# A change to a kernel

A Trainium2 kernel in Tile for eight cores. Each change is traced through the code before it is run; then its result is given, and at the end why.

## The inputs

From the reference program:

~~~python
D_MODEL = 2048
BATCH = 1
SEQ = 512
DEPTH = 1
HEAD_DIM = 64
N_Q_HEADS = 16
N_KV_HEADS = 2
Q_PER_KV = N_Q_HEADS // N_KV_HEADS
ATTN_WIDTH = N_Q_HEADS * HEAD_DIM
KV_WIDTH = N_KV_HEADS * HEAD_DIM
WINDOW = 128
BLOCK = 128
ROPE_THETA = 10000.0
CONV_WIDTH = D_MODEL - ATTN_WIDTH
CONV_GROUPS = CONV_WIDTH // HEAD_DIM
SHORT_CONV_K = 3
MIX_WIDTH = ATTN_WIDTH + CONV_WIDTH
IN_WIDTH = ATTN_WIDTH + 2 * KV_WIDTH + 3 * CONV_WIDTH
D_FF = 5632
FFN_CONV_K = 3
LN_EPS = 1e-5
DEEPNORM_ALPHA = (2 * DEPTH) ** 0.25
DEEPNORM_BETA = (8 * DEPTH) ** -0.25
NEG_INF = -1e30
kernel_name = "hymba_swa_sink_shortconv_convffn_deepnorm"
_drawn_inputs = setup_float32
def setup_float32(seed: int = 0) -> dict:
    key = jax.random.key(0)
    ks = jax.random.split(key, 12)
    f32 = jnp.float32
    x = jax.random.normal(ks[0], (BATCH, SEQ, D_MODEL), f32)
    w_in = jax.random.normal(ks[1], (DEPTH, D_MODEL, IN_WIDTH), f32) * D_MODEL ** -0.5
    attn_sinks = jax.random.normal(ks[2], (DEPTH, N_Q_HEADS), f32) * 0.5
    short_conv_w = jax.random.normal(ks[3], (DEPTH, SHORT_CONV_K, CONV_WIDTH), f32) * SHORT_CONV_K ** -0.5
    w_out = jax.random.normal(ks[4], (DEPTH, MIX_WIDTH, D_MODEL), f32) * (MIX_WIDTH ** -0.5 * DEEPNORM_BETA)
    ln1_g = 1.0 + 0.02 * jax.random.normal(ks[5], (DEPTH, D_MODEL), f32)
    ln1_b = 0.02 * jax.random.normal(ks[6], (DEPTH, D_MODEL), f32)
    ffn_w_up = jax.random.normal(ks[7], (DEPTH, D_MODEL, 2 * D_FF), f32) * D_MODEL ** -0.5
    ffn_conv_w = jax.random.normal(ks[8], (DEPTH, FFN_CONV_K, 2 * D_FF), f32) * FFN_CONV_K ** -0.5
    ffn_w_down = jax.random.normal(ks[9], (DEPTH, D_FF, D_MODEL), f32) * (D_FF ** -0.5 * DEEPNORM_BETA)
    ln2_g = 1.0 + 0.02 * jax.random.normal(ks[10], (DEPTH, D_MODEL), f32)
    ln2_b = 0.02 * jax.random.normal(ks[11], (DEPTH, D_MODEL), f32)
    return {"x": x, "w_in": w_in, "attn_sinks": attn_sinks, "short_conv_w": short_conv_w,
            "w_out": w_out, "ln1_g": ln1_g, "ln1_b": ln1_b, "ffn_w_up": ffn_w_up,
            "ffn_conv_w": ffn_conv_w, "ffn_w_down": ffn_w_down, "ln2_g": ln2_g, "ln2_b": ln2_b}
def setup_float32(seed=0):
    import zlib
    import numpy as np
    out = dict(_drawn_inputs(seed))
    spreads = {}
    factors = {'attn_sinks': 22.813, 'ln2_g': 8.208, 'ln2_b': 8.33}
    for name, (base, spread) in spreads.items():
        noise = np.random.default_rng([zlib.crc32(name.encode()), seed]).standard_normal(out[name].shape)
        drawn = base * np.exp(spread * noise) if base else spread * noise
        out[name] = __import__('jax').numpy.asarray(drawn.astype(out[name].dtype))
    for name, factor in factors.items():
        out[name] = (out[name] * factor).astype(out[name].dtype)
    return out
def setup_inputs():
    return {k: jnp.asarray(v).astype(jnp.bfloat16) for k, v in setup_float32(0).items()}
~~~

## The kernel

This version passes the check below.

~~~python
import numpy as np
import ml_dtypes
from concourse import bass, mybir
BF = mybir.dt.bfloat16
F32 = mybir.dt.float32
OP = mybir.AluOpType
AF = mybir.ActivationFunctionType
ALL = ("core_a", "core_b", "hbm")
ALPHA = 2.0 ** 0.25
EPS = 1e-5
NEG = -1e30
H = 256
def input_shard_spec():
    return {
        "w_out": (None, None, ALL),
        "ffn_w_down": (None, None, ALL),
        "short_conv_w": (None, None, ALL),
        "attn_sinks": (None, ALL),
    }
def _constants():
    mats = np.zeros((128, 4, 128), np.float32)
    mats[:, 0, :] = np.eye(128)
    for b in (0, 64):
        for i in range(32):
            mats[b + 32 + i, 1, b + i] = -1.0
            mats[b + i, 1, b + 32 + i] = 1.0
    for i in range(64):
        mats[i, 2, i] = 1.0
        mats[i, 2, 64 + i] = 1.0
    for b in (0, 64):
        for i in range(32):
            mats[32 + i, 3, b + i] = -1.0
            mats[i, 3, b + 32 + i] = 1.0
    inv = 10000.0 ** (-np.arange(32, dtype=np.float64) / 32)
    ang = np.arange(512, dtype=np.float64)[None, :] * inv[:, None]
    trig = np.stack([np.tile(np.cos(ang), (4, 1)), np.tile(np.sin(ang), (4, 1))], 1)
    return mats.astype(ml_dtypes.bfloat16), trig.astype(np.float32).astype(ml_dtypes.bfloat16)
def kernel(tc, ins, outs):
    nc = tc.nc
    PE, V, A, G, SP = nc.tensor, nc.vector, nc.scalar, nc.gpsimd, nc.sync
    x, w_in, w_up, w_dn = ins["x"], ins["w_in"], ins["ffn_w_up"], ins["ffn_w_down"]
    cw = ins["ffn_conv_w"]
    out = outs[0]
    mats_np, trig_np = _constants()
    mats_d = nc.inline_tensor(mats_np, name="c_mats")
    trig_d = nc.inline_tensor(trig_np, name="c_trig")
    from contextlib import ExitStack
    with ExitStack() as es:
        pp = es.enter_context(tc.sbuf_pool(name="pp", bufs=1))
        wp = es.enter_context(tc.sbuf_pool(name="wp", bufs=1))
        tp = es.enter_context(tc.sbuf_pool(name="tp", bufs=2))
        ps = es.enter_context(tc.psum_pool(name="ps", bufs=8))
        KB = 1024
        def bank(shape, dt, name):
            return ps.tile(shape, dt, tag="b", name=name)
        xin = wp.tile([128, 4, 2048], BF, name="xin", offset=0)
        xT = wp.tile([128, 16, 512], BF, name="xT", offset=16 * KB)
        wi = [wp.tile([128, 16, 128], BF, name=f"wi{i}", offset=(32 + 4 * i) * KB) for i in range(5)]
        HW = H + 2
        hR = [[wp.tile([128, 8, HW], BF, name=f"hR{h}{j}", offset=52 * KB + (2 * h + j) * 4160) for j in range(2)] for h in range(2)]
        mR = [pp.tile([128, 8 * 130], F32, name=f"mR{i}") for i in range(4)]
        mRv = [[mR[h * 2 + p][:].bitcast(BF)[:, 0 : 8 * H].rearrange("p (r f) -> p r f", r=8) for p in range(2)] for h in range(2)]
        oRf = [t[:].rearrange("p (r f) -> p r f", r=8) for t in mR]
        oRv = [t[:].bitcast(BF).rearrange("p (r f) -> p r f", r=8) for t in mR]
        aR = [[pp.tile([128, 8, H], BF, name=f"aR{h}{j}") for j in range(5)] for h in range(2)]
        aH = [pp.tile([64, 8, H], BF, name=f"aH{h}") for h in range(2)]
        aHc = [pp.tile([128, 4, H], BF, name=f"aHc{h}") for h in range(2)]
        sR = [pp.tile([128, 8, 4], F32, name=f"sR{h}") for h in range(2)]
        recv = [m for m in mR] + [t for r in hR for t in r] + [t for r in aR for t in r] + aH + sR
        mats = pp.tile([128, 4, 128], BF, name="mats")
        trig = pp.tile([128, 2, 512], BF, name="trig")
        mask = pp.tile([128, 3, 256], BF, name="mask")
        wo = pp.tile([128, 16, 256], BF, name="wo")
        wuA = [pp.tile([128, 16, 256], BF, name=f"wuA{s}") for s in range(2)]
        KB0 = 9
        wuB0 = pp.tile([128, KB0, 960], BF, name="wuB0")
        xoT = pp.tile([128, 2, 512], BF, name="xoT")
        xoG = pp.tile([128, 2, 512], BF, name="xoG")
        vrows = pp.tile([128, 128], BF, name="vrows")
        vec = pp.tile([128, 72], F32, name="vec")
        gown = pp.tile([128, 4], F32, name="gown")
        sink = pp.tile([128, 2], F32, name="sink")
        sinkb = pp.tile([128, 2], BF, name="sinkb")
        kr = pp.tile([128, 640], BF, name="kr")
        vtok = pp.tile([128, 4, 64], BF, name="vtok")
        chs = pp.tile([128, 514], BF, name="chs")
        ones = pp.tile([128, 128], BF, name="ones")
        mhalf = pp.tile([128, 2], F32, name="mhalf")
        stc = pp.tile([128, 11, 2], F32, name="stc")
        pid = SP.partition_id()
        pidv = V.partition_id()
        pida = A.partition_id()
        ident = mats[:, 0, :]
        es.enter_context(tc.manual_schedule(engines={mybir.EngineType.PE, mybir.EngineType.Pool, mybir.EngineType.SP}))
        def after(d, e):
            tc.add_manual_dep(d.ins, e.ins.name, mybir.DependencyInfo(mybir.DependencyClass.Sync, mybir.DependencyReason.DATA), reason="pace")
        paced = []
        def pace(o, i):
            d = SP.dma_start(out=o, in_=i)
            if len(paced) >= 3:
                after(d, paced[-3])
            paced.append(d)
            return d
        SP.dma_start(out=mats[:], in_=mats_d[:, :, :])
        SP.dma_start(out=xin[:, 0, :], in_=x[0, 0:128, :])
        SP.dma_start(out=xin[:, 1, :], in_=x[0, 128:256, :])
        def load_wi(i, cols):
            o = 0
            for c0, n in cols:
                SP.dma_start(out=wi[i][:, :, o : o + n], in_=w_in[0, :, bass.ds(c0, n)].rearrange("(k p) f -> p k f", p=128))
                o += n
        load_wi(0, [((pid // 4) * 64 + 1024, 64), ((pid // 4) * 64 + 1152, 64)])
        SP.dma_start(out=xin[:, 2, :], in_=x[0, 256:384, :])
        SP.dma_start(out=xin[:, 3, :], in_=x[0, 384:512, :])
        SP.dma_start(out=trig[:], in_=trig_d[:, :, :])
        load_wi(1, [(pid * 128, 128)])
        V.memset(vrows[:], 0.0)
        cw3 = cw[0, :, :].rearrange("t (s f) -> t s f", s=2)
        SP.dma_start(out=sinkb[:], in_=ins["attn_sinks"][0, :].partition_broadcast(128))
        for t in range(3):
            for s in range(2):
                SP.dma_start(out=vrows[t * 11 + s * 5 : t * 11 + s * 5 + 5, :], in_=cw[0, t, bass.ds(pid * 704 + 5632 * s, 640)].rearrange("(c f) -> c f", c=5))
        SP.dma_start(out=vrows[65:68, :], in_=ins["short_conv_w"][0, :, :])
        SP.dma_start(out=vrows[33:49, :], in_=ins["ln1_g"][0, :].rearrange("(k f) -> k f", f=128))
        load_wi(2, [(pid * 128 + 2304, 128)])
        SP.dma_start(out=vrows[49:65, :], in_=ins["ln1_b"][0, :].rearrange("(k f) -> k f", f=128))
        for t in range(3):
            SP.dma_start(out=vrows[t * 11 + 10 : t * 11 + 11, :].rearrange("t (s f) -> t s f", s=2), in_=cw3[t : t + 1, :, bass.ds(pid * 704 + 640, 64)])
        load_wi(3, [(pid * 128 + 3328, 128)])
        load_wi(4, [(pid * 128 + 1280, 128)])
        for q in range(2):
            pace(wo[:, q * 8 : q * 8 + 8, :], ins["w_out"][0, q * 1024 : q * 1024 + 1024, :].rearrange("(k p) f -> p k f", p=128))
        for q in range(2):
            for s in range(2):
                pace(wuA[s][:, q * 8 : q * 8 + 8, :], w_up[0, q * 1024 : q * 1024 + 1024, bass.ds(pid * 704 + 5632 * s, 256)].rearrange("(k p) f -> p k f", p=128))
        def load_wuB(t, k0, ka, kb):
            for s in range(2):
                pace(t[:, ka - k0 : kb - k0, s * 512 : s * 512 + 448], w_up[0, ka * 128 : kb * 128, bass.ds(pid * 704 + 5632 * s + 256, 448)].rearrange("(k p) f -> p k f", p=128))
        load_wuB(wuB0, 0, 0, 5)
        load_wuB(wuB0, 0, 5, 9)
        V.memset(ones[:], 1.0)
        V.memset(mhalf[:], -0.5)
        V.memset(kr[:, 0:128], 0.0)
        V.memset(chs[:, 0:2], 0.0)
        G.memset(mask[:], 0.0)
        G.memset(mask[:, 0, 0:128], NEG)
        G.affine_select(out=mask[:], in_=mask[:], pattern=[[0, 3], [1, 256]], compare_op=OP.is_gt, fill=NEG, base=0, channel_multiplier=-1)
        G.affine_select(out=mask[:], in_=mask[:], pattern=[[0, 3], [-1, 256]], compare_op=OP.is_ge, fill=NEG, base=128, channel_multiplier=1)
        V.tensor_copy(sink[:], sinkb[:])
        nsem = 4 + 6 + 12 + 4
        cc = es.enter_context(tc.collective(replica_groups=[list(range(8))], shared_outs=[t[:] for t in recv], sems=nsem))
        sem_i = [0]
        def gather(dst, src, acq):
            s = cc.sems[sem_i[0]]
            sem_i[0] += 1
            inc = cc.remote_dma_broadcast_einops(dst, src, remote_sem=s, repeat="R p f -> S p R f")
            cc.wait_inc(s, 16, acquire=[acq])
        def copy_to(eng, o, i):
            if eng is A:
                A.activation(o, i, AF.Copy)
            else:
                V.tensor_copy(o, i)
        def tr_block(tb):
            for g in range(2):
                t = bank([128, 8, 128], BF, f"xt{tb}{g}")
                for j in range(8):
                    kb = g * 8 + j
                    PE.transpose(t[:, j, :], xin[:, tb, kb * 128 : (kb + 1) * 128], ident)
                copy_to((V, A)[g], xT[:, g * 8 : g * 8 + 8, tb * 128 : (tb + 1) * 128], t[:])
        def proj(i, h):
            t = bank([128, H], F32, f"pj{i}{h}")
            for k in range(16):
                PE.matmul(t[:], wi[i][:, k, :], xT[:, k, h * H : (h + 1) * H], start=(k == 0), stop=(k == 15))
            return t
        def cosv(h):
            return trig[:, 0, h * H : (h + 1) * H]
        def sinv(h):
            return trig[:, 1, h * H : (h + 1) * H]
        def kv_post(h, t):
            kvb = tp.tile([128, H], BF, tag="kvb", bufs=1)
            A.activation(kvb[:], t[:], AF.Copy)
            kd = bank([128, 2, H], F32, f"kd{h}")
            PE.matmul(kd[:, 0, :], mats[:, 2, :], kvb[:], start=True, stop=True)
            PE.matmul(kd[:, 1, :], mats[:, 3, :], kvb[:], start=True, stop=True)
            vt = bank([128, 2, 128], BF, f"vt{h}")
            for b in range(2):
                PE.transpose(vt[:, b, :], kvb[:, b * 128 : (b + 1) * 128], ident)
            A.activation(vtok[:, 2 * h : 2 * h + 2, :], vt[:, :, 64:128], AF.Copy)
            t1 = tp.tile([128, H], BF, tag="t1")
            t2 = tp.tile([128, H], BF, tag="t2")
            V.tensor_tensor(t1[:], kd[:, 0, :], cosv(h), op=OP.mult)
            V.tensor_tensor(t2[:], kd[:, 1, :], sinv(h), op=OP.mult)
            V.tensor_tensor(kr[:, 128 + h * H : 128 + (h + 1) * H], t1[:], t2[:], op=OP.add)
        def q_post(h, t):
            qb = tp.tile([128, H], BF, tag="qb")
            A.activation(qb[:], t[:], AF.Copy, scale=0.125)
            qd = bank([128, H], F32, f"qd{h}")
            PE.matmul(qd[:], mats[:, 1, :], qb[:], start=True, stop=True)
            t1 = tp.tile([128, H], BF, tag="t1")
            t2 = tp.tile([128, H], BF, tag="t2")
            qr = tp.tile([128, H], BF, tag="qr")
            V.tensor_tensor(t1[:], qb[:], cosv(h), op=OP.mult)
            V.tensor_tensor(t2[:], qd[:], sinv(h), op=OP.mult)
            V.tensor_tensor(qr[:], t1[:], t2[:], op=OP.add)
            return qr
        def scores(h, qr):
            ss = wp.tile([128, 2, 2, 256], F32, name=f"ss{h}", offset=4 * KB * h)
            mx = tp.tile([128, 4], F32, tag="mx")
            for hd in range(2):
                sp = bank([128, 2, 256], F32, f"sp{h}{hd}")
                for b in range(2):
                    PE.matmul(sp[:, b, :], qr[hd * 64 : hd * 64 + 64, b * 128 : (b + 1) * 128],
                              kr[hd * 64 : hd * 64 + 64, (2 * h + b) * 128 : (2 * h + b) * 128 + 256], start=True, stop=True)
                for b in range(2):
                    V.tensor_tensor_reduce(out=ss[:, hd, b, :], in0=sp[:, b, :], in1=mask[:, h + b if h == 0 else 1, :],
                                           scale=1.0, scalar=sink[:, hd : hd + 1], op0=OP.add, op1=OP.max,
                                           accum_out=mx[:, hd * 2 + b : hd * 2 + b + 1])
            ng = tp.tile([128, 4], F32, tag="ng")
            V.tensor_scalar(ng[:], mx[:], -1.0, None, op0=OP.mult)
            ek = tp.tile([128, 4], F32, tag="ek")
            sm = tp.tile([128, 4], F32, tag="sm")
            pu = wp.tile([128, 4, 256], BF, name=f"pu{h}", offset=(8 + 2 * h) * KB)
            for hd in range(2):
                A.activation(ek[:, 2 * hd : 2 * hd + 2], ng[:, 2 * hd : 2 * hd + 2], AF.Exp, bias=sink[:, hd : hd + 1])
                for b in range(2):
                    u = hd * 2 + b
                    A.activation(pu[:, u, :], ss[:, hd, b, :], AF.Exp, bias=ng[:, u : u + 1], accum_out=sm[:, u : u + 1])
            dn = tp.tile([128, 4], F32, tag="dn")
            V.tensor_tensor(dn[:], sm[:], ek[:], op=OP.add)
            rc = tp.tile([128, 4], F32, tag="rc")
            V.reciprocal(rc[:], dn[:])
            for u in range(4):
                V.tensor_scalar(pu[:, u, :], pu[:, u, :], rc[:, u : u + 1], None, op0=OP.mult)
            return pu
        def ptr(h, pn):
            pT = wp.tile([128, 8, 128], BF, name=f"pT{h}", offset=(12 + 2 * h) * KB)
            t = bank([128, 8, 128], BF, f"pt{h}")
            for u in range(4):
                for kb in range(2):
                    PE.transpose(t[:, u * 2 + kb, :], pn[:, u, kb * 128 : (kb + 1) * 128], ident)
            V.tensor_copy(pT[:, 0:4, :], t[:, 0:4, :])
            A.activation(pT[:, 4:8, :], t[:, 4:8, :], AF.Copy)
            return pT
        def pv(h, pT):
            o = bank([128, H], F32, f"pv{h}")
            for hd in range(2):
                for b in range(2):
                    kbs = [kb for kb in range(2) if 2 * h + b - 1 + kb >= 0]
                    for kb in kbs:
                        PE.matmul(o[hd * 64 : hd * 64 + 64, b * 128 : (b + 1) * 128], vtok[:, 2 * h + b - 1 + kb, :],
                                  pT[:, (hd * 2 + b) * 2 + kb, :], start=(kb == kbs[0]), stop=(kb == kbs[-1]))
            ma = tp.tile([128, H], BF, tag="ma")
            A.activation(ma[:], o[:], AF.Copy)
            gather(mRv[h][0], ma[:], mR[2 * h][:])
        def conv_c(h, t):
            cb = tp.tile([128, H], BF, tag="cb")
            A.activation(cb[:], t[:], AF.Copy)
            return cb
        def conv_h(h, t, cb):
            b0 = h * H
            V.tensor_tensor(chs[:, 2 + b0 : 2 + b0 + H], t[:], cb[:], op=OP.mult)
            y1 = tp.tile([128, H], BF, tag="y1", bufs=3)
            y2 = tp.tile([128, H], BF, tag="y2", bufs=2)
            y3 = tp.tile([128, H], BF, tag="y2", bufs=2)
            V.tensor_scalar(y1[:], chs[:, 2 + b0 : 2 + b0 + H], vec[:, 67:68], None, op0=OP.mult)
            V.scalar_tensor_tensor(y2[:], chs[:, 1 + b0 : 1 + b0 + H], vec[:, 66:67], y1[:], op0=OP.mult, op1=OP.add)
            V.scalar_tensor_tensor(y3[:], chs[:, b0 : b0 + H], vec[:, 65:66], y2[:], op0=OP.mult, op1=OP.add)
            return y3
        def conv_b(h, t, y3):
            mc = tp.tile([128, H], BF, tag="mc", bufs=1)
            V.tensor_tensor(mc[:], t[:], y3[:], op=OP.mult)
            gather(mRv[h][1], mc[:], mR[2 * h + 1][:])
        tr_block(0)
        tr_block(1)
        t = proj(0, 0)
        tr_block(2)
        tr_block(3)
        kv_post(0, t)
        t = proj(0, 1)
        tq0 = proj(1, 0)
        kv_post(1, t)
        tq1 = proj(1, 1)
        qrA = q_post(0, tq0)
        A.activation(xoT[:], xT[:, bass.ds(pida * 2, 2), :], AF.Copy, scale=ALPHA)
        t = proj(2, 0)
        qrB = q_post(1, tq1)
        pnA = scores(0, qrA)
        cbA = conv_c(0, t)
        t = proj(3, 0)
        vp = bank([128, 128], BF, "vp")
        PE.transpose(vp[:], vrows[:], ident)
        V.tensor_copy(vec[:], vp[:, 0:72])
        y3A = conv_h(0, t, cbA)
        pnB = scores(1, qrB)
        t = proj(4, 0)
        conv_b(0, t, y3A)
        t = proj(2, 1)
        pTA = ptr(0, pnA)
        cbB = conv_c(1, t)
        t = proj(3, 1)
        pv(0, pTA)
        y3B = conv_h(1, t, cbB)
        pTB = ptr(1, pnB)
        t = proj(4, 1)
        conv_b(1, t, y3B)
        pv(1, pTB)
        V.tensor_copy(gown[:, 0:2], vec[:, bass.ds(pidv * 2 + 33, 2)])
        V.tensor_copy(gown[:, 2:4], vec[:, bass.ds(pidv * 2 + 49, 2)])
        for j in range(2):
            V.tensor_scalar(xoG[:, j, :], xoT[:, j, :], gown[:, j : j + 1], None, op0=OP.mult)
            for h in range(2):
                V.tensor_scalar(hR[h][j][:, :, H : H + 1], vec[:, 33 + j : 49 : 2].rearrange("p (r o) -> p r o", o=1), -1.0, None, op0=OP.mult)
                V.tensor_copy(hR[h][j][:, :, H + 1 : H + 2], vec[:, 49 + j : 65 : 2].rearrange("p (r o) -> p r o", o=1))
        wuB1 = wp.tile([128, 16 - KB0, 960], BF, name="wuB1", offset=0)
        load_wuB(wuB1, KB0, KB0, 13)
        load_wuB(wuB1, KB0, 13, 16)
        wd = wp.tile([128, 44, 256], BF, name="wd", offset=16 * KB)
        us = [wp.tile([128, 516], BF, name=f"us{c}", offset=16 * KB + 44 * 512 + c * 1056) for c in range(11)]
        x1o = wp.tile([128, 2, 512], BF, name="x1o", offset=50 * KB)
        for c in range(11):
            V.memset(us[c][:, 0:2], 0.0)
        for r in range(8):
            pace(wd[:, r * 5 : r * 5 + 5, :], w_dn[0, r * 704 : r * 704 + 640, :].rearrange("(j p) f -> p j f", p=128))
        wdv = w_dn[0, :, :].rearrange("(i e q) f -> e q i f", i=4, e=2)
        for e in range(2):
            pace(wd[e * 64 : e * 64 + 64, 40:44, :], wdv[e, 640:704, :, :])
        def oproj(h, j):
            t = bank([128, H], F32, f"op{h}{j}")
            for k in range(16):
                PE.matmul(t[:], wo[:, k, j * 128 : (j + 1) * 128], mRv[h][k // 8][:, k % 8, :], start=(k == 0), stop=(k == 15))
            hg = tp.tile([128, H], BF, tag="ma")
            V.scalar_tensor_tensor(hg[:], t[:], gown[:, j : j + 1], xoG[:, j, h * H : (h + 1) * H], op0=OP.mult, op1=OP.add)
            gather(hR[h][j][:, :, 0:H], hg[:], hR[h][j][:])
            hb = tp.tile([128, H], BF, tag=f"hb{j}")
            V.tensor_tensor(hb[:], xoT[:, j, h * H : (h + 1) * H], t[:], op=OP.add)
            sq = tp.tile([128, H], BF, tag=f"sq{j}", bufs=1)
            A.activation(sq[:], hb[:], AF.Square)
            return hb, sq
        def stats(h, hs):
            t = bank([128, 4], F32, f"st{h}")
            for tb in range(2):
                for s in range(2):
                    for j in range(2):
                        PE.matmul(t[:, tb * 2 + s : tb * 2 + s + 1], hs[j][s][:, tb * 128 : (tb + 1) * 128], ones[:, 0:1], start=(j == 0), stop=(j == 1))
            sf = tp.tile([128, 4], F32, tag="sf")
            V.tensor_copy(sf[:], t[:])
            gather(sR[h][:], sf[:], sR[h][:])
        def rstd_of(tot, n, tag):
            me = tp.tile([128, n, 2], F32, tag=tag + "me")
            V.tensor_scalar(me[:], tot, 1.0 / 2048, None, op0=OP.mult)
            m2 = tp.tile([128, n], F32, tag=tag + "m2")
            V.tensor_tensor(m2[:], me[:, :, 0], me[:, :, 0], op=OP.mult)
            va = tp.tile([128, n], F32, tag=tag + "va")
            V.scalar_tensor_tensor(va[:], me[:, :, 1], EPS, m2[:], op0=OP.add, op1=OP.subtract)
            rs = tp.tile([128, n], F32, tag=tag + "rs")
            G.tensor_tensor(rs[:], va[:], mhalf[:, 0:n], op=OP.pow)
            mr = tp.tile([128, n], F32, tag=tag + "mr")
            V.tensor_tensor(mr[:], me[:, :, 0], rs[:], op=OP.mult)
            return rs, mr
        def ln1_scale(h):
            tot = tp.tile([128, 2, 2], F32, tag="tot")
            V.tensor_reduce(tot[:].rearrange("p a b -> p (a b)"), sR[h][:].rearrange("p r c -> p c r"), axis=mybir.AxisListType.X, op=OP.add)
            rs, mr = rstd_of(tot[:], 2, "l1")
            dg = tp.tile([128, 4, 128], BF, tag="dg", bufs=1)
            for i, v in enumerate((rs, mr)):
                for tb in range(2):
                    V.tensor_scalar(dg[:, i * 2 + tb, :], ident, v[:, tb : tb + 1], None, op0=OP.mult)
            t = bank([128, 2, H], F32, f"bc{h}")
            for i in range(2):
                for tb in range(2):
                    PE.matmul(t[:, i, tb * 128 : (tb + 1) * 128], ones[:], dg[:, i * 2 + tb, :], start=True, stop=True)
            bc = tp.tile([128, 2, H], BF, tag="bc")
            V.tensor_copy(bc[:, 0, :], t[:, 0, :])
            A.activation(bc[:, 1, :], t[:, 1, :], AF.Copy)
            return bc
        def own_x1(h, bc, hs):
            for j in range(2):
                w = x1o[:, j, h * H : (h + 1) * H]
                V.tensor_tensor(w, hs[j][0][:], bc[:, 0, :], op=OP.mult)
                V.tensor_tensor(w, w, bc[:, 1, :], op=OP.subtract)
                V.tensor_scalar(w, w, gown[:, j : j + 1], gown[:, 2 + j : 3 + j], op0=OP.mult, op1=OP.add)
        KO = [r * 2 + j for j in range(2) for r in range(8)]
        def wslice(c, k):
            s, j = divmod(c, 5)
            if c < 10 and j < 2:
                return wuA[s][:, k, j * 128 : j * 128 + 128]
            t, kk = (wuB0, k) if k < KB0 else (wuB1, k - KB0)
            o = 384 if c == 10 else s * 512 + (j - 2) * 128
            return t[:, kk, o : o + 128]
        def up_mm(c, h):
            n = HW if h == 0 else H
            t = bank([128, HW], F32, f"up{h}{c}")
            if h == 0 and c == 7:
                for w in (wuB0, wuB1):
                    V.tensor_copy(w[:, :, 448:512], w[:, :, 896:960])
            for i, k in enumerate(KO):
                PE.matmul(t[:, 0:n], wslice(c, k), hR[h][k % 2][:, k // 2, 0:n], start=(i == 0), stop=(i == 15))
            return t
        def cvec(c, tap):
            return vec[:, tap * 11 + c : tap * 11 + c + 1]
        def conv_u(c, h, t, bc):
            b0 = h * H
            if h == 0:
                V.tensor_copy(stc[:, c, :], t[:, H : H + 2])
            z = tp.tile([128, H], BF, tag="t1")
            m = tp.tile([128, H], BF, tag="t2")
            v0 = tp.tile([128, H], BF, tag="qr")
            v1 = tp.tile([128, H], BF, tag="y2", bufs=2)
            v2 = tp.tile([128, H], BF, tag="y1", bufs=3)
            u = us[c][:, 2 + b0 : 2 + b0 + H]
            V.tensor_tensor(z[:], t[:, 0:H], bc[:, 0, :], op=OP.mult)
            A.activation(m[:], bc[:, 1, :], AF.Identity, scale=stc[:, c, 0:1], bias=stc[:, c, 1:2])
            V.tensor_tensor(u, z[:], m[:], op=OP.add)
            A.activation(v0[:], u, AF.Copy, scale=cvec(c, 2))
            V.scalar_tensor_tensor(v1[:], us[c][:, 1 + b0 : 1 + b0 + H], cvec(c, 1), v0[:], op0=OP.mult, op1=OP.add)
            V.scalar_tensor_tensor(v2[:], us[c][:, b0 : b0 + H], cvec(c, 0), v1[:], op0=OP.mult, op1=OP.add)
            return v2
        def act_pair(j, h, ta, tg, bc):
            va = conv_u(j, h, ta, bc)
            vg = conv_u(5 + j, h, tg, bc)
            sa = tp.tile([128, H], BF, tag="qb")
            A.activation(sa[:], va[:], AF.Silu)
            at = tp.tile([128, H], BF, tag="ma")
            V.tensor_tensor(at[:], sa[:], vg[:], op=OP.mult)
            gather(aR[h][j][:], at[:], aR[h][j][:])
        def act_half(h, t, bc):
            v2 = conv_u(10, h, t, bc)
            sa = tp.tile([128, H], BF, tag="qb")
            A.activation(sa[64:128, :], v2[0:64, :], AF.Silu)
            at = tp.tile([64, H], BF, tag="mc", bufs=1)
            V.tensor_tensor(at[:], sa[64:128, :], v2[64:128, :], op=OP.mult)
            gather(aH[h][:], at[:], aH[h][:])
            av = aH[h][:].rearrange("p (i e) f -> p e i f", e=2)
            V.tensor_copy(aHc[h][0:64, :, :], av[:, 0, :, :])
            V.tensor_copy(aHc[h][64:128, :, :], av[:, 1, :, :])
        hsA = [oproj(0, 0), oproj(0, 1)]
        hsB = [oproj(1, 0)]
        stats(0, hsA)
        hsB.append(oproj(1, 1))
        ta = up_mm(0, 0)
        stats(1, hsB)
        tg = up_mm(5, 0)
        bcA = ln1_scale(0)
        act_pair(0, 0, ta, tg, bcA)
        for j in range(1, 5):
            ta, tg = up_mm(j, 0), up_mm(5 + j, 0)
            if j == 2:
                bcB = ln1_scale(1)
            act_pair(j, 0, ta, tg, bcA)
        t = up_mm(10, 0)
        act_half(0, t, bcA)
        own_x1(0, bcA, hsA)
        own_x1(1, bcB, hsB)
        for j in range(5):
            ta, tg = up_mm(j, 1), up_mm(5 + j, 1)
            act_pair(j, 1, ta, tg, bcB)
        t = up_mm(10, 1)
        act_half(1, t, bcB)
        x1t = wp.tile([128, 4, 256], BF, name="x1t", offset=13 * KB + 512)
        xp = bank([128, 4, 256], BF, "x1ps")
        for tb in range(4):
            for j in range(2):
                PE.transpose(xp[:, tb, j * 128 : (j + 1) * 128], x1o[:, j, tb * 128 : (tb + 1) * 128], ident)
        A.activation(x1t[:], xp[:], AF.Copy)
        gb = wp.tile([128, 2, 2048], BF, name="gb", offset=52 * KB)
        SP.dma_start(out=gb[:, 0, :], in_=ins["ln2_g"][0, :].partition_broadcast(128))
        SP.dma_start(out=gb[:, 1, :], in_=ins["ln2_b"][0, :].partition_broadcast(128))
        def down(tb):
            h, o0 = tb // 2, (tb % 2) * 128
            t = bank([128, 256], F32, f"dn{tb}")
            n = 0
            for j in range(5):
                for r in range(8):
                    PE.matmul(t[:], aR[h][j][:, r, o0 : o0 + 128], wd[:, r * 5 + j, :], start=(n == 0), stop=False)
                    n += 1
            for i in range(4):
                PE.matmul(t[:], aHc[h][:, i, o0 : o0 + 128], wd[:, 40 + i, :], start=False, stop=(i == 3))
            of = tp.tile([128, 130], F32, tag="ho")
            o = of[:].bitcast(BF)
            V.scalar_tensor_tensor(o[:, 0:256], x1t[:, tb, :], ALPHA, t[:], op0=OP.mult, op1=OP.add, accum_out=of[:, 128:129])
            sq = tp.tile([128, 256], BF, tag="cb")
            A.activation(sq[:], o[:, 0:256], AF.Square, accum_out=of[:, 129:130])
            gather(oRf[tb], of[:], mR[tb][:])
        def finish(tb):
            rv = oRv[tb]
            rf = oRf[tb]
            tot = tp.tile([128, 1, 2], F32, tag="tot2")
            V.tensor_reduce(tot[:].rearrange("p a b -> p (a b)"), rf[:, :, 128:130].rearrange("p r c -> p c r"), axis=mybir.AxisListType.X, op=OP.add)
            rs, mr = rstd_of(tot[:], 1, "l2")
            st = wp.tile([128, 8, 256], BF, name=f"so{tb}", offset=(60 + 4 * (tb % 2)) * KB)
            for g in range(2):
                y = st[:, g * 4 : g * 4 + 4, :]
                V.tensor_scalar(y, rv[:, g * 4 : g * 4 + 4, 0:256], rs[:, 0:1], mr[:, 0:1], op0=OP.mult, op1=OP.subtract)
                gg = gb[:, 0, g * 1024 : (g + 1) * 1024].rearrange("p (r f) -> p r f", r=4)
                bb = gb[:, 1, g * 1024 : (g + 1) * 1024].rearrange("p (r f) -> p r f", r=4)
                V.tensor_tensor(y, y, gg, op=OP.mult)
                V.tensor_tensor(y, y, bb, op=OP.add)
                SP.dma_start(out=out[0, tb * 128 : (tb + 1) * 128, g * 1024 : (g + 1) * 1024], in_=y.rearrange("p r f -> p (r f)"))
        for tb in range(4):
            down(tb)
            if tb:
                finish(tb - 1)
        finish(3)
~~~

## The check

Each version is built for the chip and then run in the instruction-level simulator with its race detector on. The run must end, and the outputs must be finite and agree with the reference within bounds. A version can fail by a data race, a semaphore race, a deadlock, NaN or inf, wrong values, a read of memory that it has not written, or a refusal by the build. The simulator fills memory that was never written with NaN and refuses most reads of bytes that still belong to an earlier tile. Tile gives a tile its slot at its first write; tiles of one tag take their slots in the order in which the code first writes them, while other ready work may be reordered; a deadlock over slots is found when the kernel is built.

## Change 1, to the kernel above

~~~diff
--- before.py
+++ after.py
@@ -91,14 +91,14 @@
         pidv = V.partition_id()
         pida = A.partition_id()
         ident = mats[:, 0, :]
-        es.enter_context(tc.manual_schedule(engines={mybir.EngineType.PE, mybir.EngineType.Pool, mybir.EngineType.SP}))
+        es.enter_context(tc.manual_schedule(engines={mybir.EngineType.PE, mybir.EngineType.Pool, mybir.EngineType.SP, mybir.EngineType.DVE, mybir.EngineType.Activation}))
         def after(d, e):
             tc.add_manual_dep(d.ins, e.ins.name, mybir.DependencyInfo(mybir.DependencyClass.Sync, mybir.DependencyReason.DATA), reason="pace")
         paced = []
         def pace(o, i):
             d = SP.dma_start(out=o, in_=i)
-            if len(paced) >= 3:
-                after(d, paced[-3])
+            if len(paced) >= 2:
+                after(d, paced[-2])
             paced.append(d)
             return d
         SP.dma_start(out=mats[:], in_=mats_d[:, :, :])
@@ -114,19 +114,20 @@
         SP.dma_start(out=xin[:, 3, :], in_=x[0, 384:512, :])
         SP.dma_start(out=trig[:], in_=trig_d[:, :, :])
         load_wi(1, [(pid * 128, 128)])
-        V.memset(vrows[:], 0.0)
+        def cw_rows(t):
+            SP.dma_start(out=vrows[t * 11 : t * 11 + 10, :].rearrange("(s c) f -> s c f", s=2),
+                         in_=cw3[t, :, bass.ds(pid * 704, 640)].rearrange("s (c f) -> s c f", c=5))
         cw3 = cw[0, :, :].rearrange("t (s f) -> t s f", s=2)
         SP.dma_start(out=sinkb[:], in_=ins["attn_sinks"][0, :].partition_broadcast(128))
-        for t in range(3):
-            for s in range(2):
-                SP.dma_start(out=vrows[t * 11 + s * 5 : t * 11 + s * 5 + 5, :], in_=cw[0, t, bass.ds(pid * 704 + 5632 * s, 640)].rearrange("(c f) -> c f", c=5))
         SP.dma_start(out=vrows[65:68, :], in_=ins["short_conv_w"][0, :, :])
+        load_wi(2, [(pid * 128 + 2304, 128)])
         SP.dma_start(out=vrows[33:49, :], in_=ins["ln1_g"][0, :].rearrange("(k f) -> k f", f=128))
-        load_wi(2, [(pid * 128 + 2304, 128)])
         SP.dma_start(out=vrows[49:65, :], in_=ins["ln1_b"][0, :].rearrange("(k f) -> k f", f=128))
-        for t in range(3):
-            SP.dma_start(out=vrows[t * 11 + 10 : t * 11 + 11, :].rearrange("t (s f) -> t s f", s=2), in_=cw3[t : t + 1, :, bass.ds(pid * 704 + 640, 64)])
+        cw_rows(0)
         load_wi(3, [(pid * 128 + 3328, 128)])
+        cw_rows(1)
+        cw_rows(2)
+        SP.dma_start(out=vrows[0:33, :].rearrange("(t c) (s f) -> t c s f", c=11, s=2)[:, 10, :, :], in_=cw3[:, :, bass.ds(pid * 704 + 640, 64)])
         load_wi(4, [(pid * 128 + 1280, 128)])
         for q in range(2):
             pace(wo[:, q * 8 : q * 8 + 8, :], ins["w_out"][0, q * 1024 : q * 1024 + 1024, :].rearrange("(k p) f -> p k f", p=128))
@@ -138,6 +139,7 @@
                 pace(t[:, ka - k0 : kb - k0, s * 512 : s * 512 + 448], w_up[0, ka * 128 : kb * 128, bass.ds(pid * 704 + 5632 * s + 256, 448)].rearrange("(k p) f -> p k f", p=128))
         load_wuB(wuB0, 0, 0, 5)
         load_wuB(wuB0, 0, 5, 9)
+        V.memset(vrows[:], 0.0)
         V.memset(ones[:], 1.0)
         V.memset(mhalf[:], -0.5)
         V.memset(kr[:, 0:128], 0.0)
@@ -146,7 +148,8 @@
         G.memset(mask[:, 0, 0:128], NEG)
         G.affine_select(out=mask[:], in_=mask[:], pattern=[[0, 3], [1, 256]], compare_op=OP.is_gt, fill=NEG, base=0, channel_multiplier=-1)
         G.affine_select(out=mask[:], in_=mask[:], pattern=[[0, 3], [-1, 256]], compare_op=OP.is_ge, fill=NEG, base=128, channel_multiplier=1)
-        V.tensor_copy(sink[:], sinkb[:])
+        dmy = pp.tile([128, 2], F32, name="dmy")
+        A.activation(dmy[:], mhalf[:], AF.Exp)
         nsem = 4 + 6 + 12 + 4
         cc = es.enter_context(tc.collective(replica_groups=[list(range(8))], shared_outs=[t[:] for t in recv], sems=nsem))
         sem_i = [0]
@@ -176,9 +179,11 @@
             return trig[:, 0, h * H : (h + 1) * H]
         def sinv(h):
             return trig[:, 1, h * H : (h + 1) * H]
-        def kv_post(h, t):
+        def kv_cast(h, t):
             kvb = tp.tile([128, H], BF, tag="kvb", bufs=1)
             A.activation(kvb[:], t[:], AF.Copy)
+            return kvb
+        def kv_post(h, kvb):
             kd = bank([128, 2, H], F32, f"kd{h}")
             PE.matmul(kd[:, 0, :], mats[:, 2, :], kvb[:], start=True, stop=True)
             PE.matmul(kd[:, 1, :], mats[:, 3, :], kvb[:], start=True, stop=True)
@@ -191,9 +196,11 @@
             V.tensor_tensor(t1[:], kd[:, 0, :], cosv(h), op=OP.mult)
             V.tensor_tensor(t2[:], kd[:, 1, :], sinv(h), op=OP.mult)
             V.tensor_tensor(kr[:, 128 + h * H : 128 + (h + 1) * H], t1[:], t2[:], op=OP.add)
-        def q_post(h, t):
+        def q_cast(h, t):
             qb = tp.tile([128, H], BF, tag="qb")
             A.activation(qb[:], t[:], AF.Copy, scale=0.125)
+            return qb
+        def q_post(h, qb):
             qd = bank([128, H], F32, f"qd{h}")
             PE.matmul(qd[:], mats[:, 1, :], qb[:], start=True, stop=True)
             t1 = tp.tile([128, H], BF, tag="t1")
@@ -221,10 +228,12 @@
             sm = tp.tile([128, 4], F32, tag="sm")
             pu = wp.tile([128, 4, 256], BF, name=f"pu{h}", offset=(8 + 2 * h) * KB)
             for hd in range(2):
-                A.activation(ek[:, 2 * hd : 2 * hd + 2], ng[:, 2 * hd : 2 * hd + 2], AF.Exp, bias=sink[:, hd : hd + 1])
                 for b in range(2):
                     u = hd * 2 + b
                     A.activation(pu[:, u, :], ss[:, hd, b, :], AF.Exp, bias=ng[:, u : u + 1], accum_out=sm[:, u : u + 1])
+                A.activation(ek[:, 2 * hd : 2 * hd + 2], ng[:, 2 * hd : 2 * hd + 2], AF.Exp, bias=sink[:, hd : hd + 1])
+            return pu, sm, ek
+        def probs(pu, sm, ek):
             dn = tp.tile([128, 4], F32, tag="dn")
             V.tensor_tensor(dn[:], sm[:], ek[:], op=OP.add)
             rc = tp.tile([128, 4], F32, tag="rc")
@@ -275,42 +284,50 @@
         t = proj(0, 0)
         tr_block(2)
         tr_block(3)
-        kv_post(0, t)
+        kvbA = kv_cast(0, t)
         t = proj(0, 1)
-        tq0 = proj(1, 0)
-        kv_post(1, t)
-        tq1 = proj(1, 1)
-        qrA = q_post(0, tq0)
-        A.activation(xoT[:], xT[:, bass.ds(pida * 2, 2), :], AF.Copy, scale=ALPHA)
+        kv_post(0, kvbA)
+        kvbB = kv_cast(1, t)
+        t = proj(1, 0)
+        kv_post(1, kvbB)
+        qbA = q_cast(0, t)
+        t = proj(1, 1)
+        V.tensor_copy(sink[:], sinkb[:])
+        qrA = q_post(0, qbA)
+        qbB = q_cast(1, t)
         t = proj(2, 0)
-        qrB = q_post(1, tq1)
-        pnA = scores(0, qrA)
+        qrB = q_post(1, qbB)
+        pA = scores(0, qrA)
         cbA = conv_c(0, t)
         t = proj(3, 0)
+        pB = scores(1, qrB)
         vp = bank([128, 128], BF, "vp")
         PE.transpose(vp[:], vrows[:], ident)
         V.tensor_copy(vec[:], vp[:, 0:72])
         y3A = conv_h(0, t, cbA)
-        pnB = scores(1, qrB)
         t = proj(4, 0)
+        pnA = probs(*pA)
         conv_b(0, t, y3A)
+        A.activation(xoT[:], xT[:, bass.ds(pida * 2, 2), :], AF.Copy, scale=ALPHA)
         t = proj(2, 1)
+        cbB = conv_c(1, t)
         pTA = ptr(0, pnA)
-        cbB = conv_c(1, t)
+        pnB = probs(*pB)
         t = proj(3, 1)
+        y3B = conv_h(1, t, cbB)
         pv(0, pTA)
-        y3B = conv_h(1, t, cbB)
         pTB = ptr(1, pnB)
         t = proj(4, 1)
         conv_b(1, t, y3B)
         pv(1, pTB)
+        A.activation(dmy[:], mhalf[:], AF.Silu)
         V.tensor_copy(gown[:, 0:2], vec[:, bass.ds(pidv * 2 + 33, 2)])
         V.tensor_copy(gown[:, 2:4], vec[:, bass.ds(pidv * 2 + 49, 2)])
         for j in range(2):
             V.tensor_scalar(xoG[:, j, :], xoT[:, j, :], gown[:, j : j + 1], None, op0=OP.mult)
-            for h in range(2):
-                V.tensor_scalar(hR[h][j][:, :, H : H + 1], vec[:, 33 + j : 49 : 2].rearrange("p (r o) -> p r o", o=1), -1.0, None, op0=OP.mult)
-                V.tensor_copy(hR[h][j][:, :, H + 1 : H + 2], vec[:, 49 + j : 65 : 2].rearrange("p (r o) -> p r o", o=1))
+        for j in range(2):
+            V.tensor_scalar(hR[0][j][:, :, H : H + 1], vec[:, 33 + j : 49 : 2].rearrange("p (r o) -> p r o", o=1), -1.0, None, op0=OP.mult)
+            V.tensor_copy(hR[0][j][:, :, H + 1 : H + 2], vec[:, 49 + j : 65 : 2].rearrange("p (r o) -> p r o", o=1))
         wuB1 = wp.tile([128, 16 - KB0, 960], BF, name="wuB1", offset=0)
         load_wuB(wuB1, KB0, KB0, 13)
         load_wuB(wuB1, KB0, 13, 16)
@@ -365,6 +382,8 @@
             for i, v in enumerate((rs, mr)):
                 for tb in range(2):
                     V.tensor_scalar(dg[:, i * 2 + tb, :], ident, v[:, tb : tb + 1], None, op0=OP.mult)
+            return dg
+        def ln1_bc(h, dg):
             t = bank([128, 2, H], F32, f"bc{h}")
             for i in range(2):
                 for tb in range(2):
@@ -390,9 +409,6 @@
         def up_mm(c, h):
             n = HW if h == 0 else H
             t = bank([128, HW], F32, f"up{h}{c}")
-            if h == 0 and c == 7:
-                for w in (wuB0, wuB1):
-                    V.tensor_copy(w[:, :, 448:512], w[:, :, 896:960])
             for i, k in enumerate(KO):
                 PE.matmul(t[:, 0:n], wslice(c, k), hR[h][k % 2][:, k // 2, 0:n], start=(i == 0), stop=(i == 15))
             return t
@@ -415,11 +431,10 @@
             V.scalar_tensor_tensor(v1[:], us[c][:, 1 + b0 : 1 + b0 + H], cvec(c, 1), v0[:], op0=OP.mult, op1=OP.add)
             V.scalar_tensor_tensor(v2[:], us[c][:, b0 : b0 + H], cvec(c, 0), v1[:], op0=OP.mult, op1=OP.add)
             return v2
-        def act_pair(j, h, ta, tg, bc):
-            va = conv_u(j, h, ta, bc)
-            vg = conv_u(5 + j, h, tg, bc)
+        def act_pair(j, h, va, tg, bc):
             sa = tp.tile([128, H], BF, tag="qb")
             A.activation(sa[:], va[:], AF.Silu)
+            vg = conv_u(5 + j, h, tg, bc)
             at = tp.tile([128, H], BF, tag="ma")
             V.tensor_tensor(at[:], sa[:], vg[:], op=OP.mult)
             gather(aR[h][j][:], at[:], aR[h][j][:])
@@ -430,6 +445,7 @@
             at = tp.tile([64, H], BF, tag="mc", bufs=1)
             V.tensor_tensor(at[:], sa[64:128, :], v2[64:128, :], op=OP.mult)
             gather(aH[h][:], at[:], aH[h][:])
+        def half_copy(h):
             av = aH[h][:].rearrange("p (i e) f -> p e i f", e=2)
             V.tensor_copy(aHc[h][0:64, :, :], av[:, 0, :, :])
             V.tensor_copy(aHc[h][64:128, :, :], av[:, 1, :, :])
@@ -440,22 +456,39 @@
         ta = up_mm(0, 0)
         stats(1, hsB)
         tg = up_mm(5, 0)
-        bcA = ln1_scale(0)
-        act_pair(0, 0, ta, tg, bcA)
-        for j in range(1, 5):
-            ta, tg = up_mm(j, 0), up_mm(5 + j, 0)
-            if j == 2:
-                bcB = ln1_scale(1)
-            act_pair(j, 0, ta, tg, bcA)
+        dgA = ln1_scale(0)
+        bcA = ln1_bc(0, dgA)
+        act_tile = {}
+        va = conv_u(0, 0, ta, bcA)
+        ta = up_mm(1, 0)
+        dgB = ln1_scale(1)
+        act_pair(0, 0, va, tg, bcA)
+        tg = up_mm(6, 0)
+        bcB = ln1_bc(1, dgB)
+        va = conv_u(1, 0, ta, bcA)
+        act_pair(1, 0, va, tg, bcA)
+        for j in range(2, 5):
+            ta = up_mm(j, 0)
+            va = conv_u(j, 0, ta, bcA)
+            if j == 3:
+                for w in (wuB0, wuB1):
+                    V.tensor_copy(w[:, :, 448:512], w[:, :, 896:960])
+            tg = up_mm(5 + j, 0)
+            act_pair(j, 0, va, tg, bcA)
         t = up_mm(10, 0)
         act_half(0, t, bcA)
+        t = up_mm(10, 1)
         own_x1(0, bcA, hsA)
-        own_x1(1, bcB, hsB)
+        act_half(1, t, bcB)
         for j in range(5):
-            ta, tg = up_mm(j, 1), up_mm(5 + j, 1)
-            act_pair(j, 1, ta, tg, bcB)
-        t = up_mm(10, 1)
-        act_half(1, t, bcB)
+            ta = up_mm(j, 1)
+            va = conv_u(j, 1, ta, bcB)
+            tg = up_mm(5 + j, 1)
+            act_pair(j, 1, va, tg, bcB)
+            if j == 0:
+                own_x1(1, bcB, hsB)
+            if j in (1, 3):
+                half_copy(j // 2)
         x1t = wp.tile([128, 4, 256], BF, name="x1t", offset=13 * KB + 512)
         xp = bank([128, 4, 256], BF, "x1ps")
         for tb in range(4):
@@ -481,23 +514,37 @@
             sq = tp.tile([128, 256], BF, tag="cb")
             A.activation(sq[:], o[:, 0:256], AF.Square, accum_out=of[:, 129:130])
             gather(oRf[tb], of[:], mR[tb][:])
-        def finish(tb):
-            rv = oRv[tb]
-            rf = oRf[tb]
-            tot = tp.tile([128, 1, 2], F32, tag="tot2")
-            V.tensor_reduce(tot[:].rearrange("p a b -> p (a b)"), rf[:, :, 128:130].rearrange("p r c -> p c r"), axis=mybir.AxisListType.X, op=OP.add)
-            rs, mr = rstd_of(tot[:], 1, "l2")
-            st = wp.tile([128, 8, 256], BF, name=f"so{tb}", offset=(60 + 4 * (tb % 2)) * KB)
-            for g in range(2):
-                y = st[:, g * 4 : g * 4 + 4, :]
-                V.tensor_scalar(y, rv[:, g * 4 : g * 4 + 4, 0:256], rs[:, 0:1], mr[:, 0:1], op0=OP.mult, op1=OP.subtract)
-                gg = gb[:, 0, g * 1024 : (g + 1) * 1024].rearrange("p (r f) -> p r f", r=4)
-                bb = gb[:, 1, g * 1024 : (g + 1) * 1024].rearrange("p (r f) -> p r f", r=4)
-                V.tensor_tensor(y, y, gg, op=OP.mult)
-                V.tensor_tensor(y, y, bb, op=OP.add)
-                SP.dma_start(out=out[0, tb * 128 : (tb + 1) * 128, g * 1024 : (g + 1) * 1024], in_=y.rearrange("p r f -> p (r f)"))
-        for tb in range(4):
-            down(tb)
-            if tb:
-                finish(tb - 1)
-        finish(3)
+        def ln2_stats(tb):
+            tot = tp.tile([128, 2], F32, tag="tot2")
+            V.tensor_reduce(tot[:], oRf[tb][:, :, 128:130].rearrange("p r c -> p c r"), axis=mybir.AxisListType.X, op=OP.add)
+            me = tp.tile([128, 1], F32, tag="l2me")
+            V.tensor_scalar(me[:], tot[:, 0:1], 1.0 / 2048, None, op0=OP.mult)
+            m2 = tp.tile([128, 1], F32, tag="l2m2")
+            V.tensor_scalar(m2[:], me[:], me[:, 0:1], EPS, op0=OP.mult, op1=OP.subtract)
+            va = tp.tile([128, 1], F32, tag="l2va")
+            V.scalar_tensor_tensor(va[:], tot[:, 1:2], 1.0 / 2048, m2[:], op0=OP.mult, op1=OP.subtract)
+            rs = tp.tile([128, 1], F32, tag="l2rs")
+            G.tensor_tensor(rs[:], va[:], mhalf[:, 0:1], op=OP.pow)
+            return me, rs
+        stg = {}
+        def ln2_piece(tb, r0, r1, me, rs):
+            if tb not in stg:
+                stg[tb] = wp.tile([128, 8, 256], BF, name=f"so{tb}", offset=(60 + 4 * (tb % 2)) * KB + 256)
+            y = stg[tb][:, r0:r1, :]
+            n = r1 - r0
+            gg, bb = [gb[:, i, r0 * 256 : r1 * 256].rearrange("p (r f) -> p r f", r=n) for i in range(2)]
+            V.tensor_scalar(y, oRv[tb][:, r0:r1, 0:256], me[:, 0:1], rs[:, 0:1], op0=OP.subtract, op1=OP.mult)
+            V.tensor_tensor(y, y, gg, op=OP.mult)
+            V.tensor_tensor(y, y, bb, op=OP.add)
+            SP.dma_start(out=out[0, tb * 128 : (tb + 1) * 128, r0 * 256 : r1 * 256], in_=y.rearrange("p r f -> p (r f)"))
+        down(0)
+        down(1)
+        for tb in range(1, 4):
+            m = ln2_stats(tb - 1)
+            ln2_piece(tb - 1, 0, 4, *m)
+            if tb < 3:
+                down(tb + 1)
+            ln2_piece(tb - 1, 4, 8, *m)
+        m = ln2_stats(3)
+        for i in range(4):
+            ln2_piece(3, 2 * i, 2 * i + 2, *m)
~~~

### Trace

1. The diff, hunk by hunk.
 - `manual_schedule` gains DVE and Activation; `pace` waits on `paced[-2]` instead of `paced[-3]`.
 - The first `V.memset(vrows[:], 0.0)` is removed. `cw_rows(t)` replaces six conv-weight DMAs, one DMA replaces the three for rows 10, 21 and 32, and `load_wi(2)` moves.
 - `V.memset(vrows[:], 0.0)` is added after `load_wuB(wuB0, 0, 5, 9)`.
 - The `sink` copy moves later; a new tile `dmy` takes dummy Exp and Silu activations.
 - `kv_post`, `q_post` and `scores` are split into cast, post and `probs`, and the main order is rearranged (tags kvb, qb, sm, ek, bank tag b).
 - The writes of columns H and H+1 stay only for `hR[0]`.
 - `ln1_scale` splits off `ln1_bc` (tag dg, bufs=1). The `wuB` column copy moves out of `up_mm`. `act_pair`, `act_half` and `half_copy` are reordered.
 - `finish` becomes `ln2_stats` plus `ln2_piece`; the `so` offsets grow by 256 bytes.

2. All engines now run in code order. Does `pace` lock up? A load waits on the load two before it on the same queue, which is issued earlier. No later instruction is needed, so this closes.

3. Who writes `vrows`, in code order? Rows 65:68 come from `short_conv_w`, rows 33:49 from `ln1_g`, 49:65 from `ln1_b`, rows 0–9, 11–20 and 22–31 from `cw_rows`, and rows 10, 21 and 32 from the strided DMA. Only after all of these, past the `wo`, `wuA` and `wuB0` loads, stands `V.memset(vrows[:], 0.0)`. It covers all 128 rows and 128 columns.
 Could the memset still run first, the DMAs landing over it? Tile derives write-after-write edges from the order in which accesses are traced: the DMAs are first, so the memset waits for their completion. In the version before, the memset came first and the DMAs waited for it. Now every loaded row is replaced by zero.

4. Is `vrows` written again before its reader? The reader is `PE.transpose(vp[:], vrows[:], ident)`, followed by `V.tensor_copy(vec[:], vp[:, 0:72])`. No line between the memset and the transpose writes `vrows`. Hence `vec` is zero in all 72 columns on every core.

5. The zeros followed forward.
 - `vec[:, 65:68]` = 0 gives `y1`, `y2` and `y3` = 0, so every `mc` is 0.
 - `gown` = 0 makes `xoG` = 0 and `hg` = t·0 + 0 = 0. The gathered `hR` is 0, and its columns H and H+1 are 0 also.
 - `up_mm` yields 0, `stc` = 0, `u` = 0, and the taps `cvec` are 0. Silu(0)·0 = 0, so `aR` and `aH` are 0.
 - `own_x1` ends in multiply by `gown` and add `gown`: `x1o` = 0.
 - `down` gives `o` = 0·ALPHA + 0 = 0, and both accumulators are 0.

6. Does that produce inf or NaN? `hb` = `xoT` + `t` remains a real residual, so LN1's variance is positive. In `ln2_stats`, `me` = 0, `m2` = 0·0 − 1e-5 = −1e-5, and `va` = 0 + 1e-5. The power −0.5 gives about 316. `ln2_piece` gives (0 − 0)·316·g + b = b. The output is `ln2_b` at every token: finite, and independent of `x`. The reference has a normalised row scaled by `ln2_g`, whose size is near 8, so the difference is far outside any sensible bound.

7. Could something fail earlier? `cw_rows` writes `vrows[...]` viewed as `(s c) f -> s c f`, with s stepping 5 partitions and c stepping one partition in a later dim. The Trainium skill's DMA page warns that an SBUF-side DMA takes the partition from dim 0 only, and that such a form builds and runs but mis-addresses on the chip. Under that reading four of each five rows run on past the 256-byte row into whatever tile lies next in the partition. Whether the simulator models this, or reads the pattern flat, cannot be seen from the code. It remains a possible second fault. The strided view `[:, 10, :, :]` has t as dim 0 with step 11 and its later dims inside the row, so it lacks that problem.

8. Do the slots deadlock with DVE and Activation in order? `kvb` has one buffer: `kvbB` is cast after `kv_post(0, kvbA)`, whose reads on PE wait for nothing later. `sm` and `ek` have two buffers, and both halves are written before `probs`: two tiles, two slots. `dg` has one: `dgB` is written after PE's `bc0` matmuls, which precede `up_mm(1, 0)`. `sq0` has one: Activation's square for `oproj(1, 0)` waits for `stats(0)`, and PE reaches `stats(0)` after `oproj(1, 0)` without needing that square. These close.

9. Banks: do eight slots suffice? Each consumer of a bank stands after its producer, and `scores(1)` and `conv_h(0)` need only PE work already issued. `va` is consumed before `tg`'s conv in `act_pair`, and y1 has three buffers. No cycle appears.

10. Does `hR[1]` lose a needed write? For h = 1, `n = H`, so columns 256 and 257 are never read. This closes by `n = HW if h == 0 else H`.

11. The `wuB` copy of columns 448:512 is needed only by c = 10, which reads 384:512. It is issued at j = 3, before both `up_mm(10, ...)`. For `so1` the end is 64·1024 + 256 + 4096 = 69888, equal to 52·1024 + 4·4160, the end of `hR`; `gb` ends at 60 KB, below `so0`. The semaphores used are still 4 + 6 + 12 + 4 = 26.

12. Operands of the new code: `tensor_scalar(m2, me, me[:, 0:1], EPS)` has an fp32 pointer and an immediate; `pow` on Pool reads SBUF only. `dmy` reads `mhalf`, which is set earlier. `sink` is copied before `scores(0)`. `half_copy(0)` follows both sends of `aH`, and `half_copy(1)` also. All close.

13. Ranking: the memset that erases `vrows` is certain on every schedule, since the dependency itself forces it last; it surfaces only at the output comparison. The `cw_rows` addressing could surface earlier as a refusal, a race or a stray write, but only if the builder or simulator enforces the dim-0 rule. The forecast is finite wrong values: the output collapses to `ln2_b`.

Verdict before the run: it gives wrong values (chance of passing: 3 in 100).

### Result

The version read memory that it had not written, or went out of bounds.

~~~text
concourse.bass_interp.WorkerFailure: Worker process crashed during simulation: 1 (exit code 1), 2 (exit code 1), 3 (exit code 1), 4 (exit code 1), 5 (exit code 1), 6 (exit code 1), 7 (exit code 1), 8 (exit code 1)
Worker 1 raised ValueError: vrows_146: access pattern [[640, 2], [1, 640]] at element offset 0, with 2-byte elements, spans bytes [0, 1280) of each partition, counted from the tensor's first byte there, but the tensor's bytes there are [0, 256). On trn2 a run past the end does not wrap into the next partition: it lands on whatever is allocated after the tensor in the same one. Keep the access inside the tensor, or allocate one tensor that covers the whole range
(The other workers' errors are in this exception's `raised`, and on stderr.)
~~~

## Trying a fix

Step 7 names the refused view in `cw_rows`: `[640, 2]` is `s`, five rows apart, and `[1, 640]` is five 128-element rows merged, 1280 bytes against 256. Issuing one DMA per `s` makes rows dim 0. Step 3's late `vrows` memset must also move ahead of the loads.

~~~diff
--- before.py
+++ after.py
@@ -115,7 +115,8 @@
         SP.dma_start(out=trig[:], in_=trig_d[:, :, :])
         load_wi(1, [(pid * 128, 128)])
+        V.memset(vrows[:], 0.0)
         def cw_rows(t):
-            SP.dma_start(out=vrows[t * 11 : t * 11 + 10, :].rearrange("(s c) f -> s c f", s=2),
-                         in_=cw3[t, :, bass.ds(pid * 704, 640)].rearrange("s (c f) -> s c f", c=5))
+            for s in range(2):
+                SP.dma_start(out=vrows[t * 11 + s * 5 : t * 11 + s * 5 + 5, :], in_=cw[0, t, bass.ds(pid * 704 + 5632 * s, 640)].rearrange("(c f) -> c f", c=5))
         cw3 = cw[0, :, :].rearrange("t (s f) -> t s f", s=2)
         SP.dma_start(out=sinkb[:], in_=ins["attn_sinks"][0, :].partition_broadcast(128))
@@ -140,5 +141,4 @@
         load_wuB(wuB0, 0, 0, 5)
         load_wuB(wuB0, 0, 5, 9)
-        V.memset(vrows[:], 0.0)
         V.memset(ones[:], 1.0)
         V.memset(mhalf[:], -0.5)
~~~

Each conv-weight DMA now covers five partitions of 256 bytes, and the first vector instruction zeroes `vrows` before any load, so `vec` keeps its values. The memset waits for nothing, so no cycle arises. The remaining risk is the strided DMA for rows 10, 21 and 32: dim 0 steps 11 whole partitions and its later dims stay inside 128 elements, so it should pass. A fault hidden in the reordered later phases is the other risk. Chance of passing: 80 in 100.

The patched version passed the check.

The pass confirms that per-`s` loads remove the refusal, that the strided DMA for rows 10, 21 and 32 is accepted, and that the reordered phases hold in the simulator; the patched version was not run on a chip. It cures the fault. It gives up merging the six conv-weight DMAs and the late place of the `vrows` memset. Neither hunk was tested alone, so the memset's rests on step 3.

## Why change 1 failed

The deciding rule, in the Trainium skill's DMA page, is that only dim 0 of an SBUF-side DMA pattern selects partitions (a destination walked through a DGE shape register is exempt); a later run continues inside the same one. The message states the second half: a run past the end does not wrap into the next partition. Before the change each s had its own DMA, with rows in dim 0, and the memset stood ahead of them.

On a chip the data would be wrong too: by that page four of every five rows would land in whatever follows `vrows` in the partition, and the intended rows would stay unloaded (not run).

The trace in hindsight. Step 7 met the cause, then left it as "a possible second fault" because "Whether the simulator models this, or reads the pattern flat, cannot be seen from the code". The check's description does not name out-of-bounds access, but the size of one run against one row could be worked out. Step 13 then ranked the memset first as certain and forecast finite wrong values, although the DMA stands before the memset in code and is met first; the verdict foresaw a failure, but of the wrong kind.

Steps 3 to 6 describe a real second fault: the memset follows the loads. Its wrong values were never reached, and the patched version moves it ahead of the loads. Step 3's list of rows written by `cw_rows` is false, since it takes the flat reading: by the dim-0 rule each call reaches only its first and sixth row.

Step 11's 52·1024 + 4·4160 is four pitches of 4160, not the end of `hR`: the last tile holds 8·258·2 = 4128 bytes and ends 32 bytes lower, which has no bearing on this failure.

To carry over. When several DMAs are merged into one by rearranging an SBUF tile, check that only dim 0 steps partitions and multiply out the later dims against the bytes of one row; an overrun there should rank ahead of any value fault downstream.
